# Earlier start for `first_product`, and a finer-grained hand-over of the last query tile to its transposes

A Trainium2 kernel in raw Bass, reviewed for correctness before it was run.

## The reference

~~~python
import math
import jax, jax.numpy as jnp
from jax import lax
import numpy as np
D_MODEL = 1024
BATCH = 1
SEQ = 512
DEPTH = 2
N_A = DEPTH // 2
N_B = DEPTH - N_A
H_A = 4
DK_A = D_MODEL // H_A
DV_A = 2 * DK_A
WIDTH_A = H_A * DV_A
CHUNK = 128
ROPE_BASE_A = 10000.0
H_B = 16
QK_NOPE = 128
QK_ROPE = 64
V_HEAD = 128
Q_LORA = 768
KV_LORA = 512
WIDTH_B = H_B * V_HEAD
Q_BLOCK = 128
ROPE_BASE_B = 10000.0
IN_A = H_A * DK_A * 2 + WIDTH_A + WIDTH_A
IN_B = Q_LORA + WIDTH_B
DEEPNORM_ALPHA = (2.0 * DEPTH) ** 0.25
DEEPNORM_BETA = (8.0 * DEPTH) ** -0.25
def _layer_norm(x, g, b, eps=1e-5):
    xf = x.astype(jnp.float32)
    mu = jnp.mean(xf, axis=-1, keepdims=True)
    var = jnp.mean(jnp.square(xf - mu), axis=-1, keepdims=True)
    return ((xf - mu) * lax.rsqrt(var + eps)).astype(x.dtype) * g + b
def _rms_norm(x, g, eps=1e-6):
    xf = x.astype(jnp.float32)
    return (xf * lax.rsqrt(jnp.mean(jnp.square(xf), axis=-1, keepdims=True) + eps)).astype(x.dtype) * g
def _rope(x, base):
    s, d = x.shape[1], x.shape[-1]
    half = d // 2
    inv = base ** (-jnp.arange(half, dtype=jnp.float32) / half)
    ang = jnp.arange(s, dtype=jnp.float32)[:, None] * inv[None, :]
    shp = (s,) + (1,) * (x.ndim - 3) + (half,)
    cos = jnp.cos(ang).reshape(shp).astype(x.dtype)
    sin = jnp.sin(ang).reshape(shp).astype(x.dtype)
    x1, x2 = x[..., :half], x[..., half:]
    return jnp.concatenate([x1 * cos - x2 * sin, x2 * cos + x1 * sin], axis=-1)
def _chunkwise_retention(q, k, v):
    b, s, h, dk = q.shape
    dv = v.shape[-1]
    n = s // CHUNK
    def to_chunks(t):
        return t.astype(jnp.float32).reshape(b, n, CHUNK, h, t.shape[-1]).transpose(1, 0, 3, 2, 4)
    qc, kc, vc = to_chunks(q), to_chunks(k), to_chunks(v)
    lg = jnp.log1p(-jnp.exp2(-5.0 - jnp.arange(h, dtype=jnp.float32)))
    idx = jnp.arange(CHUNK, dtype=jnp.float32)
    diff = idx[:, None] - idx[None, :]
    causal = diff >= 0
    dmat = jnp.where(causal, jnp.exp(jnp.where(causal, diff, 0.0)[None] * lg[:, None, None]), 0.0)
    qdec = jnp.exp((idx + 1.0)[None, :] * lg[:, None])
    kdec = jnp.exp((CHUNK - 1.0 - idx)[None, :] * lg[:, None])
    cdec = jnp.exp(CHUNK * lg)
    def step(state, inp):
        qi, ki, vi = inp
        scores = jnp.einsum('bhcd,bhed->bhce', qi, ki) * dmat
        inner = jnp.einsum('bhce,bhev->bhcv', scores, vi)
        cross = jnp.einsum('bhcd,bhdv->bhcv', qi * qdec[None, :, :, None], state)
        state = state * cdec[None, :, None, None] + jnp.einsum(
            'bhcd,bhcv->bhdv', ki * kdec[None, :, :, None], vi)
        return state, inner + cross
    init = jnp.zeros((b, h, dk, dv), jnp.float32)
    _, out = lax.scan(step, init, (qc, kc, vc))
    return out.transpose(1, 0, 3, 2, 4).reshape(b, s, h, dv)
def _retention_layer(x, w_in, w_out):
    b, s, _ = x.shape
    hproj = x @ w_in
    qk = H_A * DK_A
    q = hproj[..., :qk].reshape(b, s, H_A, DK_A)
    k = hproj[..., qk:2 * qk].reshape(b, s, H_A, DK_A)
    v = hproj[..., 2 * qk:2 * qk + WIDTH_A].reshape(b, s, H_A, DV_A)
    gate = hproj[..., 2 * qk + WIDTH_A:]
    q = _rope(q, ROPE_BASE_A)
    k = _rope(k, ROPE_BASE_A) * (DK_A ** -0.5)
    o = _chunkwise_retention(q, k, v)
    mu = jnp.mean(o, axis=-1, keepdims=True)
    var = jnp.mean(jnp.square(o - mu), axis=-1, keepdims=True)
    o = ((o - mu) * lax.rsqrt(var + 1e-5)).astype(x.dtype).reshape(b, s, WIDTH_A)
    return (o * jax.nn.silu(gate)) @ w_out
def _shared_latent_kv(x, w_down, kv_norm, w_up):
    b, s, _ = x.shape
    c = x @ w_down
    lat = _rms_norm(c[..., :KV_LORA], kv_norm)
    k_rope = _rope(c[..., KV_LORA:], ROPE_BASE_B)
    kv = (lat @ w_up).reshape(b, s, H_B, QK_NOPE + V_HEAD)
    return kv[..., :QK_NOPE], k_rope, kv[..., QK_NOPE:]
def _causal_block_attention(q_nope, q_rope, k_nope, k_rope, v):
    b, s, h, _ = q_nope.shape
    nb = s // Q_BLOCK
    scale = (QK_NOPE + QK_ROPE) ** -0.5
    qn_b = q_nope.reshape(b, nb, Q_BLOCK, h, QK_NOPE).transpose(1, 0, 2, 3, 4)
    qr_b = q_rope.reshape(b, nb, Q_BLOCK, h, QK_ROPE).transpose(1, 0, 2, 3, 4)
    kpos = jnp.arange(s)
    def block(args):
        qn_i, qr_i, i = args
        sc = (jnp.einsum('bqhd,bkhd->bhqk', qn_i, k_nope)
              + jnp.einsum('bqhr,bkr->bhqk', qr_i, k_rope)).astype(jnp.float32) * scale
        qpos = i * Q_BLOCK + jnp.arange(Q_BLOCK)
        sc = jnp.where(kpos[None, :] <= qpos[:, None], sc, -jnp.inf)
        p = jax.nn.softmax(sc, axis=-1).astype(v.dtype)
        return jnp.einsum('bhqk,bkhd->bqhd', p, v)
    out = lax.map(block, (qn_b, qr_b, jnp.arange(nb)))
    return out.transpose(1, 0, 2, 3, 4).reshape(b, s, h, V_HEAD)
def _mla_layer(x, w_in, q_norm, w_uq, w_out, k_nope, k_rope, v):
    b, s, _ = x.shape
    hproj = x @ w_in
    q_lat, gate = hproj[..., :Q_LORA], hproj[..., Q_LORA:]
    q = (_rms_norm(q_lat, q_norm) @ w_uq).reshape(b, s, H_B, QK_NOPE + QK_ROPE)
    q_nope = q[..., :QK_NOPE]
    q_rope = _rope(q[..., QK_NOPE:], ROPE_BASE_B)
    o = _causal_block_attention(q_nope, q_rope, k_nope, k_rope, v).reshape(b, s, WIDTH_B)
    return (o * jax.nn.silu(gate)) @ w_out
def first_inputs(seed: int = 0) -> dict:
    key = jax.random.key(seed)
    ks = jax.random.split(key, 16)
    nrm = jax.random.normal
    f32 = jnp.float32
    return {
        "x": nrm(ks[0], (BATCH, SEQ, D_MODEL), f32),
        "a_w_in": nrm(ks[1], (N_A, D_MODEL, IN_A), f32) * D_MODEL ** -0.5,
        "a_w_out": nrm(ks[2], (N_A, WIDTH_A, D_MODEL), f32) * (WIDTH_A ** -0.5 * DEEPNORM_BETA),
        "b_w_in": nrm(ks[3], (N_B, D_MODEL, IN_B), f32) * D_MODEL ** -0.5,
        "b_q_norm": 1.0 + 0.02 * nrm(ks[4], (N_B, Q_LORA), f32),
        "b_w_uq": nrm(ks[5], (N_B, Q_LORA, H_B * (QK_NOPE + QK_ROPE)), f32) * Q_LORA ** -0.5,
        "b_w_out": nrm(ks[6], (N_B, WIDTH_B, D_MODEL), f32) * (WIDTH_B ** -0.5 * DEEPNORM_BETA),
        "kv_w_down": nrm(ks[7], (D_MODEL, KV_LORA + QK_ROPE), f32) * D_MODEL ** -0.5,
        "kv_norm": 1.0 + 0.02 * nrm(ks[8], (KV_LORA,), f32),
        "kv_w_up": nrm(ks[9], (KV_LORA, H_B * (QK_NOPE + V_HEAD)), f32) * KV_LORA ** -0.5,
        "ln_g": 1.0 + 0.02 * nrm(ks[10], (DEPTH, D_MODEL), f32),
        "ln_b": 0.02 * nrm(ks[11], (DEPTH, D_MODEL), f32),
    }
def first_block(x, a_w_in, a_w_out, b_w_in, b_q_norm, b_w_uq, b_w_out,
              kv_w_down, kv_norm, kv_w_up, ln_g, ln_b):
    shared = None
    for layer in range(DEPTH):
        if layer < N_A:
            y = _retention_layer(x, a_w_in[layer], a_w_out[layer])
        else:
            j = layer - N_A
            if j == 0:
                shared = _shared_latent_kv(x, kv_w_down, kv_norm, kv_w_up)
            y = _mla_layer(x, b_w_in[j], b_q_norm[j], b_w_uq[j], b_w_out[j], *shared)
        x = _layer_norm(DEEPNORM_ALPHA * x + y, ln_g[layer], ln_b[layer])
    return x
DEPTH_2 = 1
MIX_WIDTH = D_MODEL
POOL_WIDTH = MIX_WIDTH // 2
POOL_WINDOWS = (2, 4, 8, 16)
N_POOL_GROUPS = len(POOL_WINDOWS)
POOL_GROUP = POOL_WIDTH // N_POOL_GROUPS
NA_WIDTH = MIX_WIDTH - POOL_WIDTH
NA_HEAD_DIM = 64
NA_HEADS = NA_WIDTH // NA_HEAD_DIM
GRID_W = 64
WIN_ROWS = 8
WIN_COLS = 16
COL_BLOCK = 16
COL_BAND = 2 * WIN_COLS
N_COL_BLOCKS = GRID_W // COL_BLOCK
D_FF = 4 * D_MODEL
IN_WIDTH = POOL_WIDTH + 3 * NA_WIDTH
EPS = 1e-6
def rmsnorm(x, g):
    x32 = x.astype(jnp.float32)
    y = x32 * lax.rsqrt(jnp.mean(jnp.square(x32), axis=-1, keepdims=True) + EPS)
    return y.astype(x.dtype) * g
def pool_mixer(u, w_pool, pool_scale):
    B, T, _ = u.shape
    u32 = u.astype(jnp.float32)
    cs = jnp.concatenate([jnp.zeros((B, 1, POOL_WIDTH), jnp.float32),
                          jnp.cumsum(u32, axis=1)], axis=1)
    t = jnp.arange(T)
    outs = []
    for gi, w in enumerate(POOL_WINDOWS):
        sl = slice(gi * POOL_GROUP, (gi + 1) * POOL_GROUP)
        lo = jnp.clip(t - w // 2, 0, T)
        hi = jnp.clip(t - w // 2 + w, 0, T)
        cs_g = cs[:, :, sl]
        win_sum = jnp.take(cs_g, hi, axis=1) - jnp.take(cs_g, lo, axis=1)
        mean = win_sum / (hi - lo).astype(jnp.float32)[None, :, None]
        outs.append(mean - u32[:, :, sl])
    pooled = jnp.stack(outs, axis=2).astype(u.dtype)
    mixed = jnp.einsum('btgc,gcd->btgd', pooled, w_pool)
    return mixed.reshape(B, T, POOL_WIDTH) * pool_scale
def neighbourhood_attention(q, k, v, rpb):
    B, T, H, dh = q.shape
    rows = T // GRID_W
    kr = min(WIN_ROWS, rows)
    scale = dh ** -0.5
    def to_grid(a):
        return a.reshape(B, rows, GRID_W, H, dh).transpose(0, 3, 1, 2, 4)
    q_g, k_g, v_g = to_grid(q), to_grid(k), to_grid(v)
    cols = np.arange(GRID_W)
    c0 = np.clip(cols - WIN_COLS // 2, 0, GRID_W - WIN_COLS)
    band_start = np.clip(np.arange(N_COL_BLOCKS) * COL_BLOCK - WIN_COLS // 2, 0, GRID_W - COL_BAND)
    key_cols = band_start[:, None] + np.arange(COL_BAND)
    q_cols = (np.arange(N_COL_BLOCKS) * COL_BLOCK)[:, None] + np.arange(COL_BLOCK)
    qc0 = c0[q_cols][:, :, None]
    kc = key_cols[:, None, :]
    col_ok = (kc >= qc0) & (kc < qc0 + WIN_COLS)
    dc_idx = np.clip(kc - q_cols[:, :, None] + WIN_COLS - 1, 0, 2 * WIN_COLS - 2)
    bias_c = rpb[:, :, dc_idx]
    col_ok_b = jnp.asarray(col_ok)[:, :, None, :]
    def row_block(r):
        r0 = jnp.clip(r - kr // 2, 0, rows - kr)
        k_rows = lax.dynamic_slice_in_dim(k_g, r0, kr, axis=2)
        v_rows = lax.dynamic_slice_in_dim(v_g, r0, kr, axis=2)
        k_band = jnp.take(k_rows, key_cols, axis=3)
        v_band = jnp.take(v_rows, key_cols, axis=3)
        q_row = lax.dynamic_index_in_dim(q_g, r, axis=2, keepdims=False)
        q_row = q_row.reshape(B, H, N_COL_BLOCKS, COL_BLOCK, dh)
        s = jnp.einsum('bhjqd,bhijkd->bhjqik', q_row, k_band).astype(jnp.float32) * scale
        dr_idx = r0 + jnp.arange(kr) - r + (WIN_ROWS - 1)
        bias = jnp.take(bias_c, dr_idx, axis=1).transpose(0, 2, 3, 1, 4)
        s = s + bias[None].astype(jnp.float32)
        s = jnp.where(col_ok_b, s, -jnp.inf)
        p = jax.nn.softmax(s.reshape(B, H, N_COL_BLOCKS, COL_BLOCK, kr * COL_BAND), axis=-1)
        p = p.reshape(B, H, N_COL_BLOCKS, COL_BLOCK, kr, COL_BAND).astype(v.dtype)
        o = jnp.einsum('bhjqik,bhijkd->bhjqd', p, v_band)
        return o.reshape(B, H, GRID_W, dh)
    out = lax.map(row_block, jnp.arange(rows))
    return out.transpose(1, 0, 3, 2, 4).reshape(B, T, H * dh)
def second_inputs(seed: int = 0) -> dict:
    key = jax.random.key(seed)
    ks = jax.random.split(key, 12)
    f32 = jnp.float32
    x = jax.random.normal(ks[0], (BATCH, SEQ, D_MODEL), f32)
    norm_mix_g = 1.0 + 0.02 * jax.random.normal(ks[1], (DEPTH_2, D_MODEL), f32)
    w_in = jax.random.normal(ks[2], (DEPTH_2, D_MODEL, IN_WIDTH), f32) * D_MODEL ** -0.5
    w_pool = jax.random.normal(ks[3], (DEPTH_2, N_POOL_GROUPS, POOL_GROUP, POOL_GROUP), f32) * POOL_GROUP ** -0.5
    pool_scale = 1.0 + 0.1 * jax.random.normal(ks[4], (DEPTH_2, POOL_WIDTH), f32)
    rpb = 0.5 * jax.random.normal(ks[5], (DEPTH_2, NA_HEADS, 2 * WIN_ROWS - 1, 2 * WIN_COLS - 1), f32)
    w_out = jax.random.normal(ks[6], (DEPTH_2, MIX_WIDTH, D_MODEL), f32) * MIX_WIDTH ** -0.5
    norm_mlp_g = 1.0 + 0.02 * jax.random.normal(ks[7], (DEPTH_2, D_MODEL), f32)
    w_up = jax.random.normal(ks[8], (DEPTH_2, D_MODEL, D_FF), f32) * D_MODEL ** -0.5
    w_down = jax.random.normal(ks[9], (DEPTH_2, D_FF, D_MODEL), f32) * D_FF ** -0.5
    final_g = 1.0 + 0.02 * jax.random.normal(ks[10], (D_MODEL,), f32)
    return {"x": x, "norm_mix_g": norm_mix_g, "w_in": w_in, "w_pool": w_pool,
            "pool_scale": pool_scale, "rpb": rpb, "w_out": w_out,
            "norm_mlp_g": norm_mlp_g, "w_up": w_up, "w_down": w_down,
            "final_g": final_g}
def second_block(x, norm_mix_g, w_in, w_pool, pool_scale, rpb, w_out,
              norm_mlp_g, w_up, w_down, final_g):
    B, T, _ = x.shape
    for l in range(DEPTH_2):
        h = rmsnorm(x, norm_mix_g[l])
        proj = h @ w_in[l]
        u = proj[..., :POOL_WIDTH]
        q, k, v = jnp.split(proj[..., POOL_WIDTH:], 3, axis=-1)
        q = q.reshape(B, T, NA_HEADS, NA_HEAD_DIM)
        k = k.reshape(B, T, NA_HEADS, NA_HEAD_DIM)
        v = v.reshape(B, T, NA_HEADS, NA_HEAD_DIM)
        a = pool_mixer(u, w_pool[l], pool_scale[l])
        b = neighbourhood_attention(q, k, v, rpb[l])
        x = x + jnp.concatenate([a, b], axis=-1) @ w_out[l]
        h = rmsnorm(x, norm_mlp_g[l])
        x = x + jnp.square(jax.nn.relu(h @ w_up[l])) @ w_down[l]
    return rmsnorm(x, final_g)
def setup_inputs(seed=0):
    out = dict(first_inputs(seed))
    for name, value in second_inputs(seed + 1).items():
        if name != "x":
            out[name + "_2"] = value
    return out
def reference(
    x, a_w_in, a_w_out, b_w_in, b_q_norm, b_w_uq, b_w_out, kv_w_down, kv_norm, kv_w_up, ln_g,
    ln_b, norm_mix_g_2, w_in_2, w_pool_2, pool_scale_2, rpb_2, w_out_2, norm_mlp_g_2, w_up_2,
    w_down_2, final_g_2,
):
    x = first_block(
        x, a_w_in, a_w_out, b_w_in, b_q_norm, b_w_uq, b_w_out, kv_w_down, kv_norm, kv_w_up,
        ln_g, ln_b,
    )
    return second_block(
        x, norm_mix_g_2, w_in_2, w_pool_2, pool_scale_2, rpb_2, w_out_2, norm_mlp_g_2, w_up_2,
        w_down_2, final_g_2,
    )
_drawn_inputs = setup_inputs
def setup_inputs(seed=0):
    import zlib
    import numpy as np
    out = dict(_drawn_inputs(seed))
    spreads = {}
    factors = {'b_q_norm': 8.0,
     'kv_norm': 8.0,
     'norm_mix_g_2': 4.723,
     'norm_mlp_g_2': 3.364,
     'final_g_2': 2.868}
    for name, (base, spread) in spreads.items():
        noise = np.random.default_rng([zlib.crc32(name.encode()), seed]).standard_normal(out[name].shape)
        drawn = base * np.exp(spread * noise) if base else spread * noise
        out[name] = __import__('jax').numpy.asarray(drawn.astype(out[name].dtype))
    for name, factor in factors.items():
        out[name] = (out[name] * factor).astype(out[name].dtype)
    return out
~~~

## The kernel before

This version passed the check below.

Parts that the change does not touch are left out, as marked.

~~~python
from contextlib import ExitStack
import numpy as np
import concourse.bass as bass
from concourse import mybir
F32 = mybir.dt.float32
F32R = mybir.dt.float32r
BF16 = mybir.dt.bfloat16
ALU = mybir.AluOpType
ACT = mybir.ActivationFunctionType
AX = mybir.AxisListType.X
P = 128
SEQ = 512
DM = 1024
TT = SEQ // P
KX = DM // P
ALPHA = 4.0 ** 0.25
LN_EPS = 1e-5
RMS_EPS = 1e-6
MASKED = -1e30
HA, DKA, DVA = 4, 256, 512
VT = DVA // P
HB, NOPE, ROPE, VH = 16, 128, 64, 128
QLORA, KVLORA = 768, 512
KQ, KC = QLORA // P, KVLORA // P
PAIRS = HB // 2
SCALE_B = float(NOPE + ROPE) ** -0.5
WINDOWS = (2, 4, 8, 16)
HN, DHN = 8, 64
GRID = 64
ROWS = SEQ // GRID
BLK = 16
BAND = 32
NBLK = GRID // BLK
SCALE_N = float(DHN) ** -0.5
BAND_START = [min(max(j * BLK - 8, 0), GRID - BAND) for j in range(NBLK)]
BIAS_W = BAND + 16
DFF = 4 * DM
KF = DFF // P
PAD = 8
FIRST_W = [slice(a, b) for a, b in ((0, 256), (256, 512), (512, 1024), (1024, 1536), (1536, 2048))]
FIRST_X = [slice(a, b) for a, b in ((0, 1), (1, 2), (2, 4), (4, 6), (6, 8))]
CUT = 384
PANEL = 2304
PAN = 2048
QK_REST = 320
PAN_R = (KX - 1) * QK_REST
A0 = 0
AO = A0 + 6 * HA
B0 = AO + 8
M0 = B0 + 5
BO = M0 + 3 * PAIRS
L0 = BO + 8
WO = L0 + 8
UP = WO + 4
DN = UP + 16
PANELS = DN + 16
APART = (B0, L0, UP)
COL_CG, COL_QG, COL_PS = 0, KC, KC + KQ
COLS = COL_PS + 4
KT_AT = [0, 512, 896, 1152]
Q_ORDER = (3, 0, 2, 1)
TURNS = [(0, 3), (0, 0), (0, 2), (0, 1), (1, 3), (1, 2), (1, 1), (2, 3), (2, 2), (3, 3)]
TRI = 1280
LAST = ((0, 0), (1, 0), (0, 1), (1, 1), (2, 0), (2, 1), (3, 0), (3, 1))
# ... lines 65 to 77 left out
def program(nc, t, out):
    with ExitStack() as ctx:
        def sb(name, shape, dt=F32, where=ctx):
            return where.enter_context(nc.sbuf_tensor(name, shape, dt))
# ... lines 82 to 84 left out
        def sem(name):
            return ctx.enter_context(nc.semaphore(name))
        bank = [ctx.enter_context(nc.psum_tensor(f"bank{i}", [P, 512], F32)) for i in range(8)]
# ... lines 88 to 340 left out
        NS = len(steps)
# ... lines 342 to 351 left out
        def parts(p):
# ... lines 353 to 355 left out
            return whi[i], wlo[i]
        def split_dots(pe, dst, a_hi, a_lo, b_hi, b_lo, start, stop):
            pe.matmul(dst, a_hi, b_hi, start=start, stop=False)
            pe.matmul(dst, a_hi, b_lo, start=False, stop=False)
# ... lines 360 to 513 left out
        def _(pe):
# ... lines 515 to 520 left out
            def tiles(p, n, nk, parts, moving, lo, hi, before, signal, ready=None):
                wh, wl = panel(p, nk)
                for m in range(lo, hi):
                    before(m)
                    for k in range(nk):
                        if m == lo:
                            need(p, n, nk, k)
                        c = slice(m * P, (m + 1) * P)
                        if ready:
                            pe.wait_ge(ready[0], k + 1)
                            pe.matmul(parts[m][:, :], wh[:, k, c], moving[0][:, k, :], start=k == 0, stop=False)
                            pe.matmul(parts[m][:, :], wl[:, k, c], moving[0][:, k, :], start=False, stop=False)
                            pe.wait_ge(ready[1], k + 1)
                            last = pe.matmul(parts[m][:, :], wh[:, k, c], moving[1][:, k, :], start=False,
                                             stop=k == nk - 1)
                            continue
                        last = split_dots(pe, parts[m][:, :], wh[:, k, c], wl[:, k, c],
                                          moving[0][:, k, :], moving[1][:, k, :], k == 0, k == nk - 1)
                    last.then_inc(signal, 1)
            def token_tiles(p, n, nk, k0, dst, start, stop, before, signal):
                wh, wl = panel(p, nk)
                for q in range(TT):
                    before(q)
                    for k in range(nk):
                        if q == 0:
                            need(p, n, nk, k)
                        r = slice(q * P, (q + 1) * P)
                        last = split_dots(pe, dst(q), xhi[:, k0 + k, r], xlo[:, k0 + k, r],
                                          wh[:, k, :], wl[:, k, :], start and k == 0, stop and k == nk - 1)
                    if stop:
                        last.then_inc(signal, 1)
                if not stop:
                    last.then_inc(half_done, 1)
            def nothing(_):
                pass
            def turn_x(src, ready, count, q):
                pe.wait_ge(ready, count + q + 1)
                for k in range(KX):
                    last = pe.transpose(bank[2 * q + k // 4][:, k % 4 * P:k % 4 * P + P],
                                        src[:, q, k * P:(k + 1) * P], ident[:, :])
                    if k % 4 == 3:
                        last.then_inc(xt_t, 1)
            def first_product(src, ready, count, round_, p, signal, turned):
                def half(c, q, k0=0, k1=4):
                    wh, wl = panel(p + c, 4)
                    pe.wait_ge(xt_lo, KX * round_ + 2 * q + c + 1)
                    for k in range(k0, k1):
                        if q == 0:
                            need(p + c, 0, 4, k)
                        r = slice(q * P, (q + 1) * P)
                        last = split_dots(pe, bank[2 * q][:, :], xhi[:, 4 * c + k, r], xlo[:, 4 * c + k, r],
                                          wh[:, k, :], wl[:, k, :], c == 0 and k == 0, c == 1 and k == 3)
                    return last
                def turn(q):
                    turn_x(src, ready, count, q)
                half(0, 0)
                if turned < 2:
                    turn(1)
                half(1, 0).then_inc(signal, 1)
                half(0, 1)
                if turned == 2:
                    turn(2)
                    half(1, 1, 0, 2)
                else:
                    half(1, 1, 0, 2)
                    turn(2)
                half(1, 1, 2, 4).then_inc(signal, 1)
                half(0, 2)
                turn(3)
                half(1, 2).then_inc(signal, 1)
                half(0, 3).then_inc(half_done, 1)
                half(1, 3).then_inc(signal, 1)
            def project_out(p0, nk, hi, lo, a0, free=None, turn=None, order=range(TT), last_in_halves=False):
                def half(n, j, first):
                    wh, wl = panel(p0 + j, 2)
                    for b in range(2):
                        kk = 2 * j + b
                        need(p0 + j, n, 2, b)
                        pe.wait_ge(ar_l, 2 * n + (a0 + kk + 1))
                        for q in order if first and b == 0 else range(TT):
                            if first and b == 0 and free:
                                free(q)
                            for c in range(2):
                                w = slice(c * 512, c * 512 + 512)
                                r = slice(q * P, (q + 1) * P)
                                last = split_dots(pe, bank[2 * q + c][:, :], hi[:, kk % 4, r], lo[:, kk % 4, r],
                                                  wh[:, b, w], wl[:, b, w], first and kk == 0, False)
                    last.then_inc(half_done, 1)
                half(0, 0, True)
                with pe.Fori(0, nk // 4 - 2) as i:
                    half(2 * i, 1, False)
                    half(2 * i, 2, False)
                half(0, nk // 2 - 3, False)
                for q, j in LAST:
                    if q == 3 and turn:
                        turn(j)
                    p = p0 + nk // 2 - 2 + j
                    wh, wl = panel(p, 2)
                    if last_in_halves and (q, j) == (3, 1):
                        break
                    for kk, c in ((0, 0), (0, 1), (1, 0), (1, 1)) if q == 0 else ((0, 0), (1, 0), (0, 1), (1, 1)):
                        if q == 0 and c == 0:
                            need(p, 0, 2, kk)
                            pe.wait_ge(ar_l, a0 + nk - 3 + 2 * j + kk)
                        w = slice(c * 512, c * 512 + 512)
                        r = slice(q * P, (q + 1) * P)
                        last = split_dots(pe, bank[2 * q + c][:, :], hi[:, 2 * j + kk, r], lo[:, 2 * j + kk, r],
                                          wh[:, kk, w], wl[:, kk, w], False, j == 1 and kk == 1)
                        if j == 1 and kk == 1:
                            last.then_inc(y_done, 1)
                    if (q, j) == (3, 0):
                        last.then_inc(half_done, 1)
                if last_in_halves:
                    r = slice((TT - 1) * P, SEQ)
                    pe.wait_ge(n_x, 3 * TT + 1)
                    for dst, w in ((bank[6][:, :], slice(0, 512)), (bank[7][:, 0:256], slice(512, 768)),
                                   (bank[0][:, 0:256], slice(768, DM))):
                        for kk in range(2):
                            last = split_dots(pe, dst, hi[:, 2 + kk, r], lo[:, 2 + kk, r], wh[:, kk, w], wl[:, kk, w],
                                              w.start == 768 and kk == 0, kk == 1)
                        last.then_inc(y_done, 1)
            A, B, E, O = bank[0:4], bank[4:8], bank[0::2], bank[1::2]
# ... lines 643 to 645 left out
            def rest(h, n):
                token_tiles(A0 + 2, n, 4, 0, lambda q: A[q][:, :], True, False,
                            lambda q: pe.wait_ge(a_gt, 4 * h + (q + 1)), a_v)
                token_tiles(A0 + 3, n, 4, 4, lambda q: A[q][:, :], False, True, nothing, a_v)
                pe.wait_ge(a_qklo, 4 * h + 4)
                for kt in range(TT):
                    for d in range(2):
                        r = slice(kt * P, (kt + 1) * P)
                        last = split_dots(pe, B[kt][:, 0:SEQ - kt * P], qk_hi[:, 2 + d, r], qk_lo[:, 2 + d, r],
                                          qk_hi[:, d, kt * P:], qk_lo[:, d, kt * P:], d == 0, d == 1)
                    last.then_inc(a_s, 1)
                tiles(A0 + 4, n, KX, A, (xhi, xlo), 0, 2, lambda m: pe.wait_ge(a_vlo, 4 * h + (m + 1)), a_g)
                pe.wait_ge(a_vlo, 4 * h + 4)
                for q in range(TT):
                    pe.wait_ge(a_slo, 4 * h + (q + 1))
                    for kt in range(q + 1):
                        r = slice(KT_AT[kt] + (q - kt) * P, KT_AT[kt] + (q - kt + 1) * P)
                        last = split_dots(pe, B[q][:, :], s_hi[:, r], s_lo[:, r], v_hi[:, kt, :], v_lo[:, kt, :],
                                          kt == 0, kt == q)
                    last.then_inc(a_o, 1)
                tiles(A0 + 5, n, KX, A[2:], (xhi, xlo), 0, 2, nothing, a_g)
                pe.wait_ge(aux["const"], 48)
                pe.wait_ge(a_on, 4 * h + 4)
                for j in range(VT):
                    for q in range(TT):
                        last = pe.transpose(B[j][:, q * P:(q + 1) * P], work[:, q, j * P:(j + 1) * P], ident[:, :])
                    last.then_inc(a_t, 1)
            wh, wl = panel(A0, KX)
            for k in range(KX):
                c = (0, 1, 2, 2, 3, 3, 4, 4)[k]
                f = [slice(m * P, (m + 1) * P) for m in range(2)]
                pe.wait_ge(f_hi, c + 1)
                pe.wait_ge(xt_hi, k + 1)
                for m in range(2):
                    pe.matmul(B[m][:, :], wh[:, k, f[m]], xhi[:, k, :], start=k == 0, stop=False)
                pe.wait_ge(w_lo if c >= 3 else f_lo, c - 2 if c >= 3 else c + 1)
                for m in range(2):
                    pe.matmul(B[m][:, :], wl[:, k, f[m]], xhi[:, k, :], start=False, stop=False)
                pe.wait_ge(xt_lo, k + 1)
                for m in range(2):
                    last = pe.matmul(B[m][:, :], wh[:, k, f[m]], xlo[:, k, :], start=False, stop=k == KX - 1)
                    if k == KX - 1:
                        last.then_inc(a_qk, 1)
            tiles(A0 + 1, 0, KX, B[2:], (xhi, xlo), 0, 2, nothing, a_qk)
            rest(0, 0)
            with pe.Fori(1, HA) as h:
                n = 6 * h
                tiles(A0, n, KX, B, (xhi, xlo), 0, 2, lambda m: pe.wait_ge(a_ot, 4 * h + (m + 1)), a_qk)
                tiles(A0 + 1, n, KX, B[2:], (xhi, xlo), 0, 2, lambda m: pe.wait_ge(a_ot, 4 * h + (m + 3)),
                      a_qk)
                rest(h, n)
            project_out(AO, HA * VT, ar_hi, ar_lo, 0,
                        lambda q: pe.wait_ge(a_gt if q < 2 else a_ot, 4 * HA + 2 + 2 * (q % 2)),
                        lambda j: turn_x(xres, n_x, 0, j))
            first_product(xres, n_x, 0, 1, B0, b_c, 2)
            token_tiles(B0 + 2, 0, 4, 0, lambda q: O[q][:, :], True, False, nothing, b_ql)
            pe.wait_ge(b_ctok, TT)
            for j in range(KC):
                for q in range(TT):
                    last = pe.transpose(E[j][:, q * P:(q + 1) * P], c_tok[:, q, j * P:(j + 1) * P], ident[:, :])
                last.then_inc(b_ct, 1)
            token_tiles(B0 + 3, 0, 4, 4, lambda q: O[q][:, :], False, True, nothing, b_ql)
            for q in range(TT):
                pe.wait_ge(b_clo, q + 1)
                r = slice(q * P, (q + 1) * P)
                for k in range(KX):
                    if q == 0 and k in (0, 3):
                        pe.wait_ge(w_lo, 2 * (M0 - 1) + 1 + (k > 0))
                    if q == 0 and k == KX - 1:
                        pe.wait_ge(b_wl, 1)
                    wh, wl = ([w[:, k * QK_REST:(k + 1) * QK_REST] for w in parts(M0 - 1)] if k < KX - 1 else
                              [wkr_hi[:, :], wkr_lo[:, :]])
                    last = split_dots(pe, E[q][:, 0:QK_REST], xhi[:, k, r], xlo[:, k, r], wh, wl, k == 0, k == KX - 1)
                last.then_inc(b_ql, 1)
            pe.wait_ge(b_qtok, 3)
            pe.wait_ge(b_qtl, 3)
            pe.wait_ge(b_ktok, 2 * 3)
            for q in range(TT):
                if q == TT - 1:
                    pe.wait_ge(b_qtok, TT)
                    pe.wait_ge(b_qtl, TT)
                    pe.wait_ge(b_ktok, 2 * TT)
                for j in range(KQ):
                    last = pe.transpose(bank[j][:, q * P:(q + 1) * P], q_tok[:, q, j * P:(j + 1) * P], ident[:, :])
                    if q == TT - 1:
                        last.then_inc(b_qt, 1)
            for q in range(TT):
                last = pe.transpose(bank[7][:, q * P:(q + 1) * P], k_tok[:, q, :], ident[:, :])
            last.then_inc(b_kr, 1)
            with pe.Fori(0, PAIRS // 2) as it:
                for s in range(2):
                    n = 6 * it
                    p = M0 + 3 * s
                    def c(per, k):
                        return 2 * per * it + (per * s + k)
                    tiles(p, n, KQ, bank[4:7], (ql_hi, ql_lo), 2, 3, nothing, m_q, None if s else (b_qhi, b_qlo))
                    tiles(p, n, KQ, bank[4:7], (ql_hi, ql_lo), 0, 2, nothing, m_q)
                    pe.wait_ge(m_gt, c(2, 2))
                    pe.wait_ge(m_og, c(2, 1))
                    tiles(p + 1, n, KC, bank[0:2], (c_hi, c_lo), 0, 2, nothing, m_kv)
                    wh, wl = panel(p + 1, KC)
                    for q in range(TT):
                        for k in range(KC):
                            r = slice(q * P, (q + 1) * P)
                            last = split_dots(pe, bank[2 + q // 2][:, q % 2 * 256:q % 2 * 256 + 256],
                                              c_hi[:, k, r], c_lo[:, k, r], wh[:, k, 256:512], wl[:, k, 256:512],
                                              k == 0, k == KC - 1)
                        if q % 2:
                            last.then_inc(m_kv, 1)
                    def score(e, q, i):
                        w = (q + 1) * P
                        r = slice(q * P, w)
                        left = (qn_hi, qn_hi, qn_lo, qr, qr)[i][:, e, r]
                        right = (kn_hi[:, e, 0:w], kn_lo[:, e, 0:w], kn_hi[:, e, 0:w], kr_hi[:, 0:w],
                                 kr_lo[:, e, 0:w])[i]
                        last = pe.matmul(bank[4 + q][:, 0:w], left, right, start=i == 0, stop=i == 4)
                        if i == 4:
                            last.then_inc(m_s, 1)
                    def scores(e):
                        for q in Q_ORDER:
                            for i in range(5):
                                score(e, q, i)
                    def turn(e, i):
                        dst = [bank[1], bank[2], bank[3]] if e == 0 else [bank[2], bank[3], bank[4]]
                        kt, q = TURNS[i]
                        if i < 4:
# ... lines 772 to 777 left out
                    def attend(e, dst):
                        for kt in range(TT):
                            if kt < 3:
                                pe.wait_ge(m_ptlo, c(6, 3 * e + kt + 1))
                            r = slice(KT_AT[kt], KT_AT[kt] + SEQ - kt * P)
                            last = split_dots(pe, dst[:, kt * P:], vb_hi[:, kt, e * VH:(e + 1) * VH],
                                              vb_lo[:, kt, e * VH:(e + 1) * VH], pt_hi[:, r], pt_lo[:, r],
                                              kt == 0, kt == TT - 1)
                        last.then_inc(m_o, 1)
                    def gate_product(m, i):
                        wh, wl = panel(p + 2, KX)
                        k, f = i // 3, slice(m * P, (m + 1) * P)
                        if m == 0 and i % 3 == 0:
                            need(p + 2, n, KX, k)
                        left, right = ((wh, xhi), (wh, xlo), (wl, xhi))[i % 3]
                        last = pe.matmul(bank[0][:, :], left[:, k, f], right[:, k, :], start=i == 0, stop=i == 23)
                        if i == 23:
# ... lines 795 to 824 left out
            def mix(g):
                pe.wait_ge(l_wl, 1)
                pe.wait_ge(l_plo, g + 1)
                if g < 2:
                    pe.wait_ge((l_vt, l_up)[g], 2)
                elif g == 2:
                    pe.wait_ge(e_oc, 2 * NS)
                else:
                    pe.wait_ge(l_mo, 3)
                split_dots(pe, bank[(2, 3, 2, 2)[g]][:, :], wp_hi[:, g, :], wp_lo[:, g, :], pool_hi[:, :], pool_lo[:, :],
                           True, True).then_inc(l_mix, 1)
            def feature(p, m, i, signal):
                k = i // 3
                wh, wl = panel(p, KX)
                if m == 0 and i % 3 == 0:
                    need(p, 0, KX, k)
                left, right = ((wh, xhi), (wh, xlo), (wl, xhi))[i % 3]
                last = pe.matmul(bank[m][:, :], left[:, k, m * P:(m + 1) * P], right[:, k, :], start=i == 0,
                                 stop=i == 23)
# ... lines 844 to 862 left out
            def mixed(kk, b):
                wh, wl = panel(WO + kk // 2, 2)
                q, c = b // 2, b % 2
                r, w = slice(q * P, (q + 1) * P), slice(c * 512, c * 512 + 512)
                hi, lo = mixed_hl[kk]
                return split_dots(pe, bank[b][:, :], hi[:, r], lo[:, r], wh[:, kk % 2, w],
                                  wl[:, kk % 2, w], kk == 0, kk == KX - 1)
            def early(b):
                if b < 2:
# ... lines 872 to 879 left out
            def pairs(i):
                hp, j = steps[i]
                if i >= 2:
                    pe.wait_ge(e_exp, 2 * (i - 1))
                elif i == 0:
                    pe.wait_ge(l_vt, 3)
                if i == 0:
# ... lines 887 to 890 left out
                for e in range(2):
                    o = bank[4 + i % 2][:, e * 256:(e + 1) * 256]
                    z = nz[hp % 2]
                    keys = [z[:, a, e, :].rearrange("p (r c) -> p r c", r=ROWS)[
                            :, :, BAND_START[j]:BAND_START[j] + BAND] for a in (2, 3)]
                    pe.matmul(o, z[:, 0, e, j * P:(j + 1) * P], keys[0], start=True, stop=False)
                    last = pe.matmul(o, z[:, 1, e, j * P:(j + 1) * P], keys[1], start=False, stop=True)
                last.then_inc(e_s, 1)
            def turns(m):
                if m >= 2:
                    pe.wait_ge(e_tlo, m - 1)
                elif m == 0:
                    pe.wait_ge(l_vt, 4)
                pe.wait_ge(e_p, 2 * m + 2)
# ... lines 905 to 910 left out
            def values(m):
# ... lines 912 to 919 left out
                for half in range(2):
                    p_ = [x[:, m % 2, :].rearrange("p (e a n) -> p e a n", e=2, a=2)[:, :, half, :]
                          for x in (npt_hi, npt_lo)]
                    last = split_dots(pe, bank[3 - m % 2][:, 0:256],
                                      nv_hi[:, hp % 2, 2 * j + half, :], nv_lo[:, hp % 2, 2 * j + half, :],
                                      p_[0], p_[1], half == 0, half == 1)
# ... lines 926 to 936 left out
            DEALT = [24 + 11 * (i + 1) if i < 11 else 145 + (9, 18, 27, 37, 47)[i - 11] for i in range(NS)]
# ... lines 938 to 984 left out
            for s in range(2):
                pe.wait_ge(xt_lo, 3 * KX + 4 * (s + 1))
                r = slice(256 * s, 256 * s + 256)
                for m in range(3):
# ... lines 989 to 998 left out
                    if s:
                        last.then_inc(u_m, 1)
            tiles(UP + 1, 0, KX, bank[2:], (xhi, xlo), 1, 2, nothing, u_m)
            with pe.Fori(0, KF // 4 - 1) as i:
                for a in range(2):
                    tiles(UP + 2 + a, 2 * i, KX, bank[2 * a:], (xhi, xlo), 0, 2,
                          lambda m: pe.wait_ge(u_r, 4 * i + (2 * a + m + 5)), u_m)
            project_out(DN, KF, dr_hi, dr_lo, HA * VT + HB + KX,
                        lambda q: pe.wait_ge(u_r, KF + min(4, 2 * q + 2)), last_in_halves=True)
        @block.scalar
        def _(act):
# ... lines 1010 to 1016 left out
            def copy(dst, src, signal, scale=1.0):
                act.activation(dst, src, ACT.Copy, scale=scale).then_inc(signal, 1)
            def first_tiles(src, hi, k0=0, count=4):
                for kk in range(k0, k0 + count):
                    copy(hi[:, kk, :], src[:, kk, :], ar_h)
            def project_out(p0, nk, src, hi, done, ready=None):
# ... lines 1023 to 1034 left out
                with act.Fori(1, nk // 4) as i:
                    for j in range(2):
                        half(j, 2 * i, 4 * i)
            def norms(y0, ln=None, rms=None, squares_to=None, scratch=None, round_=None, next_panel=None, done=0):
                def deviation(q):
                    act.wait_ge(n_mu, TT * ln + q + 1)
# ... lines 1041 to 1052 left out
                def transposed(q):
                    for c in range(2):
                        act.wait_ge(xt_t, KX * (round_ - 1) + 2 * q + c + 1)
                        copy(xhi[:, 4 * c:4 * c + 4, q * P:(q + 1) * P],
                             bank[2 * q + c][:, :].rearrange("p (k n) -> p k n", k=4), xt_hi)
                split_hi(next_panel)
                if ln is None:
# ... lines 1060 to 1067 left out
                    transposed(3)
                elif rms is None:
                    deviation(0)
                    deviation(1)
# ... lines 1072 to 1095 left out
            for c, r in enumerate(FIRST_W):
# ... lines 1097 to 1099 left out
                for k in range(FIRST_X[c].start, FIRST_X[c].stop):
                    copy(xhi[:, k, :], xt_view[:, k, :], xt_hi)
            act.wait_ge(f_hi, 5)
            act.sem_inc(w_hi, 2)
            split_hi(A0 + 1)
            act.wait_ge(xt_lo, KX)
            act.dma_start(xres[:, :, :], t["x"]).then_inc(aux["x"], 16)
            A, B, E, O = bank[0:4], bank[4:8], bank[0::2], bank[1::2]
            def head(h, last=False):
                n = 6 * h
                act.wait_ge(a_dec, 4 * h + 4)
# ... lines 1111 to 1145 left out
            def outputs(k):
                if k == HA * VT - 4:
                    act.wait_ge(a_ot, 4 * HA + 4)
                elif k == 4:
                    act.dma_start(rows[:, :, :], t["ln"][0]).then_inc(aux["rows"], 16)
                    split_hi(AO + 1, a_g, 4 * HA + 4)
            project_out(AO, HA * VT, oT, ar_hi, HA, outputs)
            norms(0, ln=0, scratch=gate[:, :, :].rearrange("p (t a) n -> p t (a n)", a=2), round_=1, next_panel=B0,
                  done=HA + 7)
            act.wait_ge(n_x, TT)
            act.dma_start(wkr[:, :], t["wkr"]).then_inc(aux["kr"], 16)
            act.dma_start(mask[:, :], t["mask"]).then_inc(aux["kr"], 16)
            act.dma_start(rope_b[:, :, :], t["rope_b"]).then_inc(aux["ropeb"], 16)
            split_hi(B0 + 2, y_done, 2 * TT)
            act.wait_ge(aux["kr"], 32)
            copy(wkr_hi[:, :], wkr[:, :], b_w)
            for q in range(TT):
                act.wait_ge(b_c, q + 1)
                act.activation(c_tok[:, q, :], E[q][:, :], ACT.Square, accum_out=small[:, 3, q:q + 1]
                               ).then_inc(b_css, 1)
            act.wait_ge(b_cms, 1)
            act.activation(small[:, 1, 0:TT], small[:, 0, 0:TT], ACT.Sqrt).then_inc(b_csd, 1)
            act.wait_ge(b_crs, 1)
            for q in range(TT):
                copy(c_tok[:, q, :], E[q][:, :], b_ctok, small[:, 2, q:q + 1])
            split_hi(B0 + 3, b_c, TT)
            for j in range(KC):
                act.wait_ge(b_ct, j + 1)
                copy(c_hi[:, j, :], E[j][:, :], b_chi, cols[:, COL_CG + j:COL_CG + j + 1])
            split_hi(B0 + 4, half_done, HA + 9, PAN_R)
            for q in range(TT):
                act.wait_ge(b_ql, q + 1)
                act.activation(q_tok[:, q, 0:512], O[q][:, :], ACT.Square, accum_out=small[:, 3, 4 + q:5 + q]
                               ).then_inc(b_qss, 1)
            split_hi(M0, b_ql, TT, PANEL)
            for q in range(TT):
                act.wait_ge(b_ql, TT + q + 1)
                act.activation(q_tok[:, q, 512:768], E[q][:, 0:256], ACT.Square, accum_out=small[:, 3, q:q + 1]
                               ).then_inc(b_qss, 1)
                act.wait_ge(b_qms, q + 1)
                act.activation(small[:, 1, 4 + q:5 + q], small[:, 0, 4 + q:5 + q], ACT.Sqrt).then_inc(b_qsd, 1)
                act.wait_ge(b_qrs, q + 1)
                copy(q_tok[:, q, 0:512], O[q][:, :], b_qtok, small[:, 2, 4 + q:5 + q])
            for j in range(KQ):
                act.wait_ge(b_qt, j + 1)
                copy(ql_hi[:, j, :], bank[j][:, :], b_qhi, cols[:, COL_QG + j:COL_QG + j + 1])
            def pairs(it, last=False):
                for s in range(2):
                    n = 6 * it
                    p = M0 + 3 * s
                    def c(per, k):
                        return 2 * per * it + (per * s + k)
                    split_hi(p + 1, m_g, c(2, 2), PAN, n)
                    act.wait_ge(m_q, c(3, 2))
                    copy(qn_hi[:, 0, :], bank[4][:, :], m_qhi)
                    act.wait_ge(m_qr32, c(1, 1))
                    for e in range(2):
                        f = slice(ROPE * e, ROPE * e + ROPE)
                        copy(qr[f, e, :], rtmp[f, 0, :], m_qhi)
                    act.wait_ge(m_q, c(3, 3))
                    copy(qn_hi[:, 1, :], bank[5][:, :], m_qhi)
                    split_hi(p + 2, m_q, c(3, 3), PAN, n)
                    for m in range(2):
                        act.wait_ge(m_kv, c(4, m + 1))
                        copy(kn_hi[:, m, :], bank[m][:, :], m_kvhi)
                    for m in range(2):
                        act.wait_ge(m_kv, c(4, m + 3))
                        copy(vb_hi[:, 2 * m:2 * m + 2, :].rearrange("p t n -> p (t n)"), bank[2 + m][:, :], m_kvhi)
                    def exps(e):
                        for i, q in enumerate(Q_ORDER):
                            w = (q + 1) * P
                            at = q * (q + 1) // 2 * P
                            act.wait_ge(m_nb, c(8, 4 * e + i + 1))
                            act.activation(prob[:, at:at + w], bank[4 + q][:, 0:w], ACT.Exp, scale=-1.0,
                                           bias=sm[:, 1, 4 * e + q:4 * e + q + 1],
                                           accum_out=sm[:, 2, 4 * e + q:4 * e + q + 1]).then_inc(m_exp, 1)
                    def turned(e, b):
                        w = (512, 384, 384)[b]
                        act.wait_ge(m_t, c(6, 3 * e + b + 1))
                        copy(pt_hi[:, (0, 512, 896)[b]:(0, 512, 896)[b] + w], bank[1 + e + b][:, 0:w], m_pthi)
                    def tanh(m):
                        act.wait_ge(m_g, c(2, m + 3))
# ... lines 1228 to 1236 left out
                    for b in range(3):
                        turned(1, b)
                    if last and s == 1:
                        act.wait_ge(bld[0], 16)
                        first_tiles(bT, br_hi, 0, 2)
# ... lines 1242 to 1256 left out
            norms(TT, ln=1, rms=0, squares_to=h_tok, scratch=mixT[:, 0:4, :].rearrange("p (t a) n -> p t (a n)", a=2),
                  round_=2, next_panel=L0, done=HA + 16)
            act.wait_ge(r_h, TT)
            act.dma_start(grow[:, :], t["grow"][1]).then_inc(aux["grow"], 16)
# ... lines 1261 to 1450 left out
        def _(dve):
# ... lines 1452 to 1454 left out
            def lo_scaled(dst, src, scale, hi, signal):
                dve.scalar_tensor_tensor(out=dst, in0=src, scalar=scale, in1=hi.bitcast(F32), op0=ALU.mult,
                                         op1=ALU.subtract).then_inc(signal, 1)
            def first_tiles(src, hi, lo, a0, k0=0, count=4):
                for kk in range(k0, k0 + count):
                    dve.wait_ge(ar_h, a0 + kk + 1)
                    lo_of(lo[:, kk, :], src[:, kk, :], hi[:, kk, :], ar_l)
            def project_out(nk, src, hi, lo, a0):
                with dve.Fori(1, nk // 4) as i:
                    for kk in range(4):
                        dve.wait_ge(ar_h, 4 * i + (a0 + kk + 1))
                        lo_of(lo[:, kk, :], src[:, bass.ds(4 * i + kk, 1), :].rearrange("p a n -> p (a n)"),
                              hi[:, kk, :], ar_l)
            def norms(y0, ln=None, rms=None, gb=None, centred=None, result=None, round_=None):
                def gather(q):
                    for c in range(2):
# ... lines 1471 to 1503 left out
                def transposed(q):
                    for c in range(2):
                        dve.wait_ge(xt_hi, KX * round_ + 2 * q + c + 1)
                        lo_of(xlo[:, 4 * c:4 * c + 4, q * P:(q + 1) * P],
                              bank[2 * q + c][:, :].rearrange("p (k n) -> p k n", k=4),
# ... lines 1509 to 1573 left out
            for k in range(KX):
                dve.wait_ge(xt_hi, k + 1)
                lo_of(xlo[:, k, :], xt_view[:, k, :], xhi[:, k, :], xt_lo)
            A, B, E, O = bank[0:4], bank[4:8], bank[0::2], bank[1::2]
# ... lines 1578 to 1666 left out
            for q in range(TT):
# ... lines 1668 to 1673 left out
                for e in range(2):
                    dve.tensor_copy(k_tok[:, q, e * ROPE:(e + 1) * ROPE], E[q][:, 256:QK_REST]).then_inc(b_ktok, 1)
                dve.wait_ge(b_qsd, q + 1)
                dve.reciprocal(small[:, 2, 4 + q:5 + q], small[:, 1, 4 + q:5 + q]).then_inc(b_qrs, 1)
                dve.wait_ge(b_qrs, q + 1)
                dve.tensor_scalar(q_tok[:, q, 512:768], E[q][:, 0:256], small[:, 2, 4 + q:5 + q], None, ALU.mult
                                  ).then_inc(b_qtl, 1)
            for j in range(KQ):
                dve.wait_ge(b_qhi, j + 1)
# ... lines 1683 to 1692 left out
            dve.wait_ge(b_krlo, 4)
            def pairs(it, last=False):
                for s in range(2):
                    def c(per, k):
# ... lines 1697 to 1931 left out
def kernel(**inputs):
# ... lines 1933 to 1990 left out
    ang = np.tile(angles(ROPE // 2), (4, 1))
# ... lines 1992 to 2001 left out
    allowed = np.tile(np.where(inside, 0.0, MASKED), (1, ROWS))
    column_of = np.repeat(np.eye(GRID).reshape(GRID, NBLK, 1, BLK), ROWS, 2).reshape(GRID, SEQ)
    a["static"] = np.tile(np.stack([column_of, allowed], 1), (2, 1, 1))
# ... lines 2005 to 2013 left out
    for name, v in a.items():
        v = np.ascontiguousarray(v, dtype=np.float32)
        arrays[f"in_{name}"] = v
        t[name] = nc.dram_tensor(f"in_{name}", v.shape, F32, kind="ExternalInput").ap()
    t["o_spill"] = nc.dram_tensor("o_spill", (HB, P, SEQ), F32).ap()
    t["v_spill"] = nc.dram_tensor("v_spill", (SEQ, SEQ), F32).ap()
    out = nc.dram_tensor("out_0", (SEQ, DM), F32, kind="ExternalOutput").ap()
# ... lines 2021 to 2024 left out
~~~

## The change

The change shortens two stalls of the tensor engine. In `first_product`, the two products that need only the high part of the transposed activations start as soon as `xt_hi` reports that part, and only the third product waits for the low part on `xt_lo`. In the query path, the last token tile's scaled copy is cut into two 256-column halves, so its transposes start with the first half. The wait for `k_tok` moves down to just before its own transposes.

~~~diff
--- before.py
+++ after.py
@@ -562,15 +562,20 @@
                         last.then_inc(xt_t, 1)
             def first_product(src, ready, count, round_, p, signal, turned):
                 def half(c, q, k0=0, k1=4):
                     wh, wl = panel(p + c, 4)
-                    pe.wait_ge(xt_lo, KX * round_ + 2 * q + c + 1)
+                    r = slice(q * P, (q + 1) * P)
+                    pe.wait_ge(xt_hi, KX * round_ + 2 * q + c + 1)
                     for k in range(k0, k1):
                         if q == 0:
                             need(p + c, 0, 4, k)
-                        r = slice(q * P, (q + 1) * P)
-                        last = split_dots(pe, bank[2 * q][:, :], xhi[:, 4 * c + k, r], xlo[:, 4 * c + k, r],
-                                          wh[:, k, :], wl[:, k, :], c == 0 and k == 0, c == 1 and k == 3)
+                        pe.matmul(bank[2 * q][:, :], xhi[:, 4 * c + k, r], wh[:, k, :], start=c == 0 and k == 0,
+                                  stop=False)
+                        pe.matmul(bank[2 * q][:, :], xhi[:, 4 * c + k, r], wl[:, k, :], start=False, stop=False)
+                    pe.wait_ge(xt_lo, KX * round_ + 2 * q + c + 1)
+                    for k in range(k0, k1):
+                        last = pe.matmul(bank[2 * q][:, :], xlo[:, 4 * c + k, r], wh[:, k, :], start=False,
+                                         stop=c == 1 and k == 3)
                     return last
                 def turn(q):
                     turn_x(src, ready, count, q)
                 half(0, 0)
@@ -720,16 +725,20 @@
             pe.wait_ge(b_qtok, 3)
             pe.wait_ge(b_qtl, 3)
             pe.wait_ge(b_ktok, 2 * 3)
             for q in range(TT):
-                if q == TT - 1:
-                    pe.wait_ge(b_qtok, TT)
-                    pe.wait_ge(b_qtl, TT)
-                    pe.wait_ge(b_ktok, 2 * TT)
                 for j in range(KQ):
+                    if q == TT - 1:
+                        if j == 0:
+                            pe.wait_ge(b_qtok, TT)
+                        elif j == 2:
+                            pe.wait_ge(b_qtok, TT + 1)
+                        elif j == 4:
+                            pe.wait_ge(b_qtl, TT)
                     last = pe.transpose(bank[j][:, q * P:(q + 1) * P], q_tok[:, q, j * P:(j + 1) * P], ident[:, :])
                     if q == TT - 1:
                         last.then_inc(b_qt, 1)
+            pe.wait_ge(b_ktok, 2 * TT)
             for q in range(TT):
                 last = pe.transpose(bank[7][:, q * P:(q + 1) * P], k_tok[:, q, :], ident[:, :])
             last.then_inc(b_kr, 1)
             with pe.Fori(0, PAIRS // 2) as it:
@@ -1184,9 +1193,13 @@
                                ).then_inc(b_qss, 1)
                 act.wait_ge(b_qms, q + 1)
                 act.activation(small[:, 1, 4 + q:5 + q], small[:, 0, 4 + q:5 + q], ACT.Sqrt).then_inc(b_qsd, 1)
                 act.wait_ge(b_qrs, q + 1)
-                copy(q_tok[:, q, 0:512], O[q][:, :], b_qtok, small[:, 2, 4 + q:5 + q])
+                if q < TT - 1:
+                    copy(q_tok[:, q, 0:512], O[q][:, :], b_qtok, small[:, 2, 4 + q:5 + q])
+                else:
+                    copy(q_tok[:, q, 0:256], O[q][:, 0:256], b_qtok, small[:, 2, 4 + q:5 + q])
+                    copy(q_tok[:, q, 256:512], O[q][:, 256:512], b_qtok, small[:, 2, 4 + q:5 + q])
             for j in range(KQ):
                 act.wait_ge(b_qt, j + 1)
                 copy(ql_hi[:, j, :], bank[j][:, :], b_qhi, cols[:, COL_QG + j:COL_QG + j + 1])
             def pairs(it, last=False):
~~~

## The check

The check is the build for the chip, then a run in the instruction-level simulator with its race detector on. The run must end, and the outputs must be finite and agree with the reference within bounds. The ways it can end:

A. it passes
B. a data race: two accesses to the same memory (SBUF, PSUM or DRAM) that nothing orders, a PSUM bank conflict among them
C. a semaphore race: a wait that different increments can meet, or an increment or clear that is not ordered with a wait and can change what the wait sees
D. deadlock or hang: instructions wait on each other for ever, whether the build finds the cycle, the simulator stops, or the run times out
E. NaN or inf turns up in an output or on the way
F. wrong values: finite, but they differ from the reference by more than the check allows
G. a read of memory that was never written or still holds another tile's data, or an access out of bounds
H. the build refuses the kernel: no space, an operand or instruction that the hardware rules do not allow, or a check of the builder such as low-precision accumulation
I. the chip stops the program with an error

## The review, before the run

**1. PSUM banks in `first_product` (least trusted).**
`turn_x` transposes tile q into `bank[2 * q + k // 4]`, so `bank[2q]` holds features 0..3 and `bank[2q+1]` holds features 4..7. Each bank has two readers:
- The scalar engine's `transposed(q)` copies `bank[2 * q + c]` to `xhi` and raises `xt_hi`.
- The vector engine's `transposed(q)` waits `dve.wait_ge(xt_hi, KX * round_ + 2 * q + c + 1)`. It then runs `lo_of(xlo[...], bank[2 * q + c]..., ...)`, which reads the same bank again and raises `xt_lo`.

`half(c, q)` accumulates into `bank[2 * q]`, the bank that held the transposed x for c = 0. In the old code `pe.wait_ge(xt_lo, KX * round_ + 2 * q + c + 1)` did two jobs. It said that `xlo` was ready, and it said that the vector engine had finished reading `bank[2q]`.

The new code begins with `pe.wait_ge(xt_hi, KX * round_ + 2 * q + c + 1)` and then issues `pe.matmul(bank[2 * q][:, :], ..., start=c == 0 and k == 0, ...)`.

Numbers for round 1, KX = 8:
- For `half(0, 1)` the tensor engine waits for `xt_hi` ≥ 11. The vector engine's read of `bank[2]` waits for exactly the same value, so one scalar copy releases both.
- That read is finished only at `xt_lo` = 11, which the tensor engine now tests after eight matmuls into `bank[2]`.
- The latest earlier wait on vector work is `half(1, 0)`, at `xt_lo` ≥ 10, which covers only banks 0 and 1.
- For q = 3, `half(1, 2)` has waited for `xt_lo` ≥ 14, while the read of `bank[6]` is released at 15.

No other visible wait closes this. `need` runs only for q == 0 and concerns weights. `turn(q)` waits on `ready`, before the transposes, and says nothing of the later low-part read.

So a tensor-engine write and a vector-engine read of one bank, on all partitions, have no order between them. By the Trainium skill's "PSUM — Partial Sum Buffer" page, two engines in the same bank and quadrant at once collide. In addition, `start=True` would replace the x from which `xlo` is being computed. The race detector should report this, and wrong low parts would be the secondary effect.

`half(1, q)` is safe on this point, because `half(0, q)` has by then waited for `xt_lo` of c = 0 and `bank[2q+1]` is not written.

**2. Counts on `xt_hi`.** The start raises it 8 times and each norm round raises it 2·4 = 8 times. `KX * round_ + 2q + c + 1` is therefore the right threshold for reading `xhi`, and only the scalar engine raises it in the code shown.

**3. Accumulation flags.** The first matmul of c = 0 has `start`, and the last low matmul of c = 1, k = 3 has `stop`. `half(1, 1, 0, 2)` has neither, as before. All three products are still issued for every k, and `last` is the final matmul, so `half_done` and `signal` still cover every weight read.

**4. Split of `q_tok`.** `b_qtok` now ends at 5: three whole tiles and two halves. For q = 3, j = 0, 1 read columns 0..255 after count 4. j = 2, 3 read 256..511 after count 5. j = 4, 5 read 512..767 after `b_qtl` 4. These match.

**5. Banks in the query transposes.** Tiles 0..2 free banks 0..5 through the unchanged waits for 3, 3 and 6. The last tile's sources are `E[3]` = bank 6 and `O[3]` = bank 7. Bank 7 is written only by the `k_tok` transposes, after `b_qtok` 5. Bank 6 is untouched there, and `b_qtl` 4 and `b_ktok` 8 are both met before the pairs use it.

**6. Deadlock.** The scalar engine reaches the `b_qt` waits only after both halves are copied. The vector engine's `b_ktok` and `b_qtl` for q = 3 do not depend on these transposes. No cycle appears.

**7. Shapes, dtypes and numerics.** The half slices match on both sides with the same scale operand. Reordering the fp32 sums is harmless. Nothing new is uninitialised.

Chances: A 4%, B 91%, C 1%, D 1%, E 0.5%, F 1.5%, G 0.5%, H 0.3%, I 0.2%.

Forecast: B.

## The result

The version failed with a data race.

~~~text
PsumBankConflict: PSUM bank conflict (core 0): PE WRITE(bank0) and the earlier DVE READ(bank0) both use PSUM bank 0, partitions 0-31, and nothing orders them: the earlier instruction is DVE instruction #240 and engine PE is only synchronized with DVE instructions through #239. Two engines may not access one 2048-byte PSUM bank within the same 32-partition quadrant at the same time, reads included and whether or not their bytes overlap (here partitions 0-127 on DVE and 0-127 on PE): the bank is one single-ported RAM per partition and the hardware does not arbitrate. On trn2 the NEFF runs to completion and NRT reports TRAINIUM_NC_ERROR_TYPE_PSUM_COLLISION (NRT_EXEC_COMPLETED_WITH_ERR, code 1004), a colliding read can return corrupted data and a colliding Activation or DVE write is mostly dropped; measured for every pairing of a PE write, an Activation read or write and a DVE read or write in one block, clean across quadrants and across banks. Order the two with a semaphore wait, or put them on different banks. (neuron-cc's scheduler fences such pairs, in a pass concourse does not run; Tile serializes the accesses to each PSUM bank.)
Prior Instruction I-6745 : DVE TensorTensor wait:S[xt_hi]>=9 out=[dt.float32r@xlo_set:[[4096, 128], [512, 4], [1, 128]]] in=[dt.float32@bank0_set:[[512, 128], [1, 512]], dt.float32@xhi_set:[[4096, 128], [512, 4], [1, 128]]] op=AluOpType.subtract  update:S[xt_lo]++1
Current Instruction I-1879 :  PE Matmult wait:S[w_lo]>=65 out=[dt.float32@bank0_set:[[512, 128], [1, 512]]] in=[dt.float32r@whi_a_set:[[2048, 128], [1, 512]], dt.float32r@xhi_set:[[4096, 128], [1, 128]]] start_tensor_calc=True stop_tensor_calc=False tile_size=(128, 128) tile_position=(0, 0) 
~~~

## The repair

A later version passed the same check. Against the failing version:

~~~diff
--- before.py
+++ after.py
@@ -557,30 +557,25 @@
                 pe.wait_ge(ready, count + q + 1)
                 for k in range(KX):
                     last = pe.transpose(bank[2 * q + k // 4][:, k % 4 * P:k % 4 * P + P],
                                         src[:, q, k * P:(k + 1) * P], ident[:, :])
                     if k % 4 == 3:
                         last.then_inc(xt_t, 1)
             def first_product(src, ready, count, round_, p, signal, turned):
                 def half(c, q, k0=0, k1=4):
                     wh, wl = panel(p + c, 4)
-                    r = slice(q * P, (q + 1) * P)
-                    pe.wait_ge(xt_hi, KX * round_ + 2 * q + c + 1)
+                    pe.wait_ge(xt_lo, KX * round_ + 2 * q + c + 1)
                     for k in range(k0, k1):
                         if q == 0:
                             need(p + c, 0, 4, k)
-                        pe.matmul(bank[2 * q][:, :], xhi[:, 4 * c + k, r], wh[:, k, :], start=c == 0 and k == 0,
-                                  stop=False)
-                        pe.matmul(bank[2 * q][:, :], xhi[:, 4 * c + k, r], wl[:, k, :], start=False, stop=False)
-                    pe.wait_ge(xt_lo, KX * round_ + 2 * q + c + 1)
-                    for k in range(k0, k1):
-                        last = pe.matmul(bank[2 * q][:, :], xlo[:, 4 * c + k, r], wh[:, k, :], start=False,
-                                         stop=c == 1 and k == 3)
+                        r = slice(q * P, (q + 1) * P)
+                        last = split_dots(pe, bank[2 * q][:, :], xhi[:, 4 * c + k, r], xlo[:, 4 * c + k, r],
+                                          wh[:, k, :], wl[:, k, :], c == 0 and k == 0, c == 1 and k == 3)
                     return last
                 def turn(q):
                     turn_x(src, ready, count, q)
                 half(0, 0)
                 if turned < 2:
                     turn(1)
                 half(1, 0).then_inc(signal, 1)
                 half(0, 1)
                 if turned == 2:
~~~

## Which parts matter

Each of these was run through the same check:

- only the part of the repair at lines 571 to 577 (from `pe.matmul(bank[2 * q][:, :], xhi[:, 4 * c + k, r], wh[:, k, :], start=`) of the failing version: failed with a data race, as before

## Why

**The fault.** In `first_product`, `half(c, q)` accumulates into `bank[2 * q]`. `turn_x` earlier put transposed features 0..3 of tile q into that same bank. Two engines read it from there: the scalar engine's `transposed(q)` copies it to `xhi` and raises `xt_hi`, and the vector engine's `transposed(q)` subtracts to form `xlo` and raises `xt_lo`.

The vector engine's read is released by `dve.wait_ge(xt_hi, KX * round_ + 2 * q + c + 1)`. The changed code releases the tensor engine's write by the same threshold: `pe.wait_ge(xt_hi, KX * round_ + 2 * q + c + 1)`. One scalar copy therefore frees both. The vector instruction signals its end on `xt_lo`, which the tensor engine now tests after the eight high-part matmuls.

**The message, counted out.**
- The DVE instruction carries `wait:S[xt_hi]>=9`. With KX = 8, that is round 1, q = 0, c = 0: 8·1 + 0 + 0 + 1 = 9.
- It reads `bank0_set` and `xhi_set`, writes `xlo_set`, and raises `xt_lo`.
- The PE instruction writes `bank0_set` with `start_tensor_calc=True stop_tensor_calc=False`, so it is `half(0, 0)` at k = 0.
- Its `wait:S[w_lo]>=65` is the weight wait from `need`. B0 = 32, and 2·32 + 1 = 65 fits the form `2 * (M0 - 1) + 1` used elsewhere in the code. That wait says nothing of bank 0.
- The tool accordingly finds PE synchronized with DVE only through #239, while the read is #240.

The same pattern holds for q = 1, 2, 3 on banks 2, 4 and 6. The check stopped at the first instance.

The old wait on `xt_lo` did two jobs. It announced that `xlo` was ready, and it announced that the bank holding the transposed x was free. Moving it later kept only the first job.

**The repair.** The effective line is the return from `pe.wait_ge(xt_hi, ...)` to `pe.wait_ge(xt_lo, KX * round_ + 2 * q + c + 1)` ahead of the first matmul. The vector instruction that reads `bank[2q]` is the one that raises `xt_lo` to that value, so the write now follows the read. This orders the two accesses and does not merely quiet the checker.

The return to `split_dots` and the move of `r` do not cure it. The run with only lines 571 to 577 restored still failed with a data race: it keeps the `xt_hi` wait in front of the write, and it also drops the later `xt_lo` wait, so `xlo` too is read without one. Its message is not printed.

The wait line alone, with the failing version's split loops kept, should be enough by the code. It was not run.

The `q_tok` split and the moved `b_ktok` wait stay in the passing version, so they have no part in the fault.

**A smaller concession.** Starting early only for c = 1 should be safe. That half writes `bank[2q]`, whose read `half(0, q)` has already waited for, while the vector engine reads `bank[2q+1]`. Not run.

**Not settled.** The evidence does not show whether `xlo` came out wrong, since the run stopped at the conflict. It also does not show what DVE instruction #239 is.

## On a chip

Yes, this can do harm on a chip: the Trainium skill's "PSUM — Partial Sum Buffer" page states that a TensorE write and a VectorE read of one bank and quadrant at the same time raise `PSUM_COLLISION` (status 1004) and that the colliding reader mostly gets wrong data, and the tool message agrees. By the code, even accesses that miss each other in time can go wrong: the `start=True` matmul may overwrite the transposed x before the vector engine has formed `xlo` from it. No run on a chip is shown.

## The review in hindsight

The review was right and chose the letter the check returned. The deciding step was to ask what the moved wait had meant beyond `xlo`: "In the old code `pe.wait_ge(xt_lo, KX * round_ + 2 * q + c + 1)` did two jobs", namely data ready and bank free. It then noticed that "one scalar copy releases both" the vector read and the tensor write.

Its numbers are right, but it did not work out the first call. It worked out `half(0, 1)` on bank 2 and q = 3 on bank 6, while the first conflict is `half(0, 0)` on bank 0, with `xt_hi` at 9. Of the extra wait in that call it remarked that `need` "concerns weights". That is correct, and the message shows it: the PE instruction's wait is `w_lo` at 65. Working the first call first would have given the reported pair exactly.

Its clearance of the query-path edits is borne out, since those lines are unchanged in the version that passed. Its remark that reordering the sums is harmless was not put to the test: the failing run stopped at the conflict, and the passing version restores the old order.

## What to carry to other kernels

When a wait is moved later or swapped for an earlier signal, list everything it ordered, including the release of a buffer that the signalling instruction reads. A product that overwrites the PSUM bank its own operand was evacuated from needs every reader of that bank finished, not only the reader whose output it uses first. If two engines wait on the same semaphore value, that wait does not order them against each other. PSUM needs that order per bank and quadrant, reads included.
